# A change to a kernel

A Trainium2 kernel in raw Bass. Each change is traced through the code before it is run; then its result is given, and at the end why.

## The inputs

From the reference program:

~~~python
D_MODEL = 1024
BATCH = 1
SEQ = 256
DEPTH = 2
D_SSM = D_MODEL // 2
SSM_GROUP = 16
SSM_GROUPS = D_SSM // SSM_GROUP
SSM_STATE = 64
DT_MIN = 1e-3
DT_MAX = 1e-1
D_ATTN = D_MODEL - D_SSM
HEAD_DIM = 64
N_HEADS = D_ATTN // HEAD_DIM
MOBA_BLOCK = 256
MOBA_TOPK = 3
Q_CHUNK = 32
REL_BUCKETS = 32
REL_MAX_DIST = 128
CONV_WIDTH = 31
D_CONV = D_MODEL
FFN_HIDDEN = 2816
FFN_CONV_WIDTH = 3
N_EVEN = (DEPTH + 1) // 2
N_ODD = DEPTH // 2
EPS = 1e-6
_first_inputs = first_inputs
_narrow_inputs = first_inputs
GRID_W = 64
CTX_LEN = 256
N_MIXERS = 2
N_MLA = (DEPTH + 1) // 2
N_HYENA = DEPTH // 2
MLA_HEADS = 16
QK_NOPE = 64
QK_ROPE = 32
QK_DIM = QK_NOPE + QK_ROPE
V_HEAD = 64
Q_LORA = 512
KV_LORA = 256
ROPE_THETA = 10000.0
Q_BLOCK = 128
HY_BANDS = 16
HY_POS_DIM = 1 + 2 * HY_BANDS
HY_FILTER_HIDDEN = 64
HY_DECAY_SLOW = math.log(100.0) / 1.5
HY_DECAY_FAST = math.log(100.0) / 0.3
HY_FILTER_INIT = 0.02
D_FF = 2816
F32 = jnp.float32
_drawn_inputs = setup_inputs
def setup_inputs(seed=0):
    out = dict(first_inputs(seed))
    for name, value in second_inputs(seed + 1).items():
        if name != "x":
            out[name + "_2"] = value
    return out
def setup_inputs(seed=0):
    import zlib
    import numpy as np
    out = dict(_drawn_inputs(seed))
    spreads = {}
    factors = {'ctx_2': 8.0,
     'c_ctx_2': 8.0,
     'mod_b_2': 8.0,
     'norm_mix_g_2': 8.0,
     'norm_ffn_g_2': 22.964,
     'mla_w_dq_2': 8.0,
     'mla_g_q_2': 8.0,
     'mla_w_uq_2': 8.0,
     'mla_w_dkv_2': 6.514,
     'mla_g_kv_2': 8.0,
     'mla_w_uk_2': 8.0,
     'mla_w_uv_2': 6.418,
     'mla_w_o_2': 6.906,
     'hy_b_in_2': 8.0,
     'hy_conv_b_2': 8.0,
     'hy_f_b1_2': 4.041,
     'hy_f_freq1_2': 8.0,
     'hy_f_b2_2': 3.249,
     'hy_f_freq2_2': 8.0,
     'hy_decay_2': 4.539,
     'hy_b_out_2': 64.0,
     'ffn_conv_b_2': 61.019}
    for name, (base, spread) in spreads.items():
        noise = np.random.default_rng([zlib.crc32(name.encode()), seed]).standard_normal(out[name].shape)
        drawn = base * np.exp(spread * noise) if base else spread * noise
        out[name] = jnp.asarray(drawn.astype(out[name].dtype))
    for name, factor in factors.items():
        out[name] = (out[name] * factor).astype(out[name].dtype)
    return out
~~~

## The kernel

This version passes the check below. Parts that the changes do not touch are left out, as marked.

~~~python
import math
from contextlib import ExitStack
import numpy as np
import concourse.bass as bass
from concourse import mybir
F32 = mybir.dt.float32
F32R = mybir.dt.float32r
BF16 = mybir.dt.bfloat16
ALU = mybir.AluOpType
ACT = mybir.ActivationFunctionType
AX_X = mybir.AxisListType.X
P = 128
T = 256
D = 1024
DT = D // P
F = 2816
FT = F // P
# ... lines 18 to 27 left out
NOPE, ROPE, VH = 64, 32, 64
# ... lines 29 to 51 left out
def consts():
    t = np.arange(T)
    ident = np.eye(P, dtype=np.float32)
    half = ROPE // 2
# ... lines 56 to 98 left out
def weight_chunks(w):
# ... lines 100 to 105 left out
    for name, n in STREAM:
        if name.startswith("ffn"):
            f = ffn[int(name[3])]
            for part, c in ffn_order():
                yield tiled(f[part][256 * c:256 * c + 256]) if part == "down" else columns_of(f[part], c, 256)
            continue
        for c in range(n):
            if name == "glu":
                yield tiled(w["ssm_glu_w"][0])
            elif name == "cm_in":
                yield columns_of(w["cm_w_in"][0], (c % 2) * 4 + c // 2, 256)
            elif name == "dkv":
                yield tiled((dkv[:, :KVL], rotary)[c])
            elif name == "uq":
                yield tiled((uq[:, 8 * c:8 * c + 8, :NOPE] if c < 2 else uq[:, :, NOPE:]).reshape(QL, 512))
            elif name == "ukv":
                yield tiled(w[("mla_w_uk_2", "mla_w_uv_2")[c]][0])
            elif name == "hy_in":
                yield columns_of(w["hy_w_in_2"][0], HY[c], 256)
            else:
                key = {"ab_in": "ab_w_in", "ab_out": "ab_w_out", "cm_out": "cm_w_out", "dq": "mla_w_dq_2", "mla_out": "mla_w_o_2",
                       "hy_out": "hy_w_out_2"}[name]
                yield columns_of(w[key][0], c, 256)
# ... lines 129 to 155 left out
        self.sem, self.n = sem, 0
# ... lines 157 to 160 left out
def build(nc, A, out):
    with ExitStack() as ctx:
        def sb(name, shape, dt=F32):
            return ctx.enter_context(nc.sbuf_tensor(name, shape, dt))
        names = {}
        def sem(name):
            if name not in names:
                names[name] = ctx.enter_context(nc.semaphore(name))
            return names[name]
        raw = [sb(f"raw{i}", [P, CHUNK]) for i in range(SLOTS)]
# ... lines 171 to 177 stand in the diff
        par = sb("par", [P, PAR_ROWS])
        mod = sb("mod", [P, 5, 48])
        silu_c = sb("silu_c", [P, 24])
        gains = sb("gains", [P, 2, DT])
        std, rstd = sb("std", [P, T]), sb("rstd", [P, T])
        ident = sb("ident_sb", [P, P])
        ones = sb("ones", [P, P])
        zeros = sb("zeros", [P, 512], BF16)
        eps = sb("eps", [P, 1])
        ARENA = 20992
        arena = sb("arena", [P, ARENA])
        def at(off, *shape):
            n = int(np.prod(shape))
            assert off + n <= ARENA, (off, shape)
            v = arena[:, off:off + n]
            if len(shape) == 2:
                v = v.rearrange("p (a b) -> p a b", a=shape[0])
            if len(shape) == 3:
                v = v.rearrange("p (a b c) -> p a b c", a=shape[0], b=shape[1])
            return v
        HALF = DT // 2 * MOD_COLS
        START_SLOTS = 3
        mod_acc = [at(START_SLOTS * HALF + i * 2 * MOD_COLS, 2, MOD_COLS) for i in range(3)]
# ... lines 201 to 206 stand in the diff
        u_t, q_t, k_t = (at(4 * T * i, UT, T) for i in range(3))
        v_tok = at(3 * 4 * T, 2, HEADS * HD)
        PREP = 4 * 4 * T
# ... lines 210 to 221 left out
        padded = at(FREE, DT, T + TAPS - 1)
        sig = at(FREE + DT * (T + TAPS - 1), 2, T)
        mean = at(FREE + DT * (T + TAPS - 1) + 512, T)
# ... lines 225 to 236 left out
        ctx_t = at(FREE + 2048, DT, T)
# ... lines 238 to 253 left out
        hy_cols = sb("hy_cols", [P, 6])
        cols_ = sb("cols", [P, 23, 16])
        small = sb("small", [P, 32])
        g1b = sb("g1b", [P, DT])
        hy_window = hf[:].rearrange("p (a b) c -> p a (b c)", a=2)
        hy_fwd, hy_bwd = at(15360, D), at(16384, D)
        hy_tmp = at(11264 + 2 * T, T)[0:HY_HID, :]
        def mla_s(h, t):
            return hf[:].rearrange("p (a t b) c -> p a t (b c)", a=2, t=2)[:, h % 2, t, :]
        def mla_p(h):
# ... lines 264 to 270 stand in the diff
        Q = {}
        def chunks(name, n):
            Q[name] = sum(k for _, k in stream)
            stream.append((name, n))
        for _name, _count in STREAM:
            chunks(_name, _count)
        LAST_FFN = 3
# ... lines 278 to 280 left out
        hi_done, lo_done, chunk_done = sem("hi_done"), sem("lo_done"), sem("chunk_done")
# ... lines 282 to 285 left out
        for m in range(2 * 4 * MOD_BLOCKS):
# ... lines 287 to 289 left out
            two = late or stage == 3
            buf, landed = ((late_mod_w if late else mla_mod_w, mla_mod_landed) if two else (mod_w, mod_landed))
            key = (two, j % n)
# ... lines 293 to 300 left out
        def ffn_columns(f):
            if f < 2:
                return Q[f"ffn{f}"], [COL["ffn_dw_w"] + (3 * f + t) * FT for t in range(3)], None, COL["ffn_dw_b"] + f * FT, None
            w, b = COL["ffn_conv_w_2"] + (f - 2) * 6 * FT, COL["ffn_conv_b_2"] + (f - 2) * 2 * FT
            return Q[f"ffn{f}"], [w + 2 * t * FT + FT for t in range(3)], [w + 2 * t * FT for t in range(3)], b + FT, b
        def steps_before(f, s):
            return not isinstance(s, int) or f + s > 0
        block = ctx.enter_context(nc.Block())
        def column(name, k=0):
            return lambda t, n=1: par[:, COL[name] + 8 * k + t:COL[name] + 8 * k + t + n]
        def norm_of(src, g, l=None, sh=0, kt=DT, width=D, parts=(h_hi, h_lo)):
            return dict(src=src, kt=kt, width=width, g=g, l=l, sh=sh, parts=parts)
        q_parts = (h_hi[:, 0:QL // P, :], h_lo[:, 0:QL // P, :])
# ... lines 314 to 339 left out
        def _(sp):
            def load(q, i=None):
                s = q % SLOTS
                more = 0 if i is None else 6 * i
                if q >= SLOTS:
                    sp.wait_ge(hi_done, q - SLOTS + 1 + more)
                    sp.wait_ge(lo_done, q - SLOTS + 1 + more)
                src = A["stream"][bass.ds(q + more, 1)].rearrange("o p n -> (o p) n")
                sp.dma_start(raw[s][:], src).then_inc(raw_landed[s], 16)
            def load_mod(m, i=None):
                more = 0 if i is None else 6 * i
                buf, landed, _, n = MOD_HALF[m]
                if m >= n:
                    sp.wait_ge(sem("mod_used"), m - n + 1 + more)
                src = A["mod_stream"][bass.ds(m + more, 1)].rearrange("o p (k n) -> (o p) k n", k=DT // 2)
                sp.dma_start(buf, src).then_inc(landed, 16)
# ... lines 356 to 414 left out
            for name in ("dq", "dkv"):
                load_plain(name)
                if name == "dq":
                    sp.wait_ge(sem("mod_used"), 2 * MB[4])
                    sp.dma_start(ctx_t, A["ctx_t"].rearrange("p (k t) -> p k t", k=DT)).then_inc(sem("ctx_landed"), 16)
                    for n, dst in (("rope_cos", rope_cos), ("rope_sin", rope_sin), ("turn", turn_w)):
                        sp.dma_start(dst, A[n]).then_inc(sem("rope_landed"), 16)
# ... lines 422 to 434 left out
            for n, dst in (("dft", dft), ("idft", idft)):
                sp.dma_start(dst, A[n].rearrange("p (a b t) -> p a b t", a=2, b=2)).then_inc(sem("hy_landed"), 16)
# ... lines 437 to 449 left out
        def _(pool):
# ... lines 451 to 475 left out
            for j in range(ST):
# ... lines 477 to 485 left out
                nc.gpsimd.tensor_tensor(s_[:, 1, :], back_a[:, 1, :], back_b[:, 0, :], ALU.add).then_inc(sem("state_ready"), 1)
# ... lines 487 to 490 left out
        def _(act):
            nxt = [0]
            def hi(q, i=None):
                s = q % SLOTS
                act.wait_ge(raw_landed[s], LANDED[q] + (0 if i is None else 32 * i))
                if q >= SLOTS:
                    act.wait_ge(chunk_done, q - SLOTS + 1 + (0 if i is None else 6 * i))
                nc.scalar.activation(w_hi[s][:], raw[s][:], ACT.Copy).then_inc(hi_done, 1)
# ... lines 499 to 502 left out
            def square(n, p):
                nc.scalar.activation(tiles_of(sq, p), tiles_of(NORMS[n]["src"], p), ACT.Square).then_inc(sem("sq_ready"), 1)
# ... lines 505 to 556 left out
            for c in range(8):
                q = Q["ab_in"] + c
                act.wait_ge(chunk_done, q + 1)
                src = bank[4 + (FILL["ab_in"] + c) % 2][:].rearrange("p (a b) -> p a b", a=2)
                if c < 6:
                    dst = (u_t, q_t, k_t)[c // 2][:, (c % 2) * 2:(c % 2) * 2 + 2, :]
                else:
                    dst = v_tok[:, :, (c - 6) * 256:(c - 5) * 256]
# ... lines 565 to 567 left out
                nc.scalar.activation(dst, src, ACT.Copy).then_inc(bank_free, 1)
                hi_upto(q + 3)
            pT = [hf[:, 4 + 2 * i:6 + 2 * i, :] for i in range(2)]
            for h in range(HEADS):
# ... lines 572 to 578 left out
                nc.scalar.activation(pT[h % 2], bank[6][:].rearrange("p (a b) -> p a b", a=2), ACT.Copy).then_inc(sem("probs_t"), 1)
                act.wait_ge(sem("head_done"), h + 1)
                r = 64 * (h % 2)
                nc.scalar.activation(q_t[r:r + 64, h // 2, :], bank[7][r:r + 64, 0:T], ACT.Copy).then_inc(sem("att_out"), 1)
            act.wait_ge(sem("att_out"), HEADS)
            for p in range(2):
                nc.scalar.activation(tiles_of(h_hi, 2 + p), tiles_of(q_t, p), ACT.Copy).then_inc(sem("part_hi"), 1)
            for n in range(UT):
                act.wait_ge(sem("y_ready"), n + 1)
                nc.scalar.activation(y_ssm[:, n, :], y_ssm[:, n, :], ACT.Gelu_apprx_tanh).then_inc(sem("gelu_done"), 1)
                if n % 2:
                    act.wait_ge(sem("gelu_done"), n + 1)
                    nc.scalar.activation(tiles_of(a_hi, n // 2), tiles_of(y_ssm, n // 2), ACT.Copy).then_inc(sem("part_hi"), 1)
            q = Q["glu"]
            act.wait_ge(chunk_done, q + 1)
            for n in range(UT):
                c0 = COL["ssm_glu_b"] + n
                ins = nc.scalar.activation(u_t[:, n, :], half(4 + n // 2, n % 2), ACT.Sigmoid, bias=par[:, c0:c0 + 1])
                if n % 2:
                    ins.then_inc(bank_free, 1)
            for p in range(2):
                act.wait_ge(sem("ssm_out"), p + 1)
                nc.scalar.activation(tiles_of(h_hi, p), tiles_of(u_t, p), ACT.Copy).then_inc(sem("part_hi"), 1)
            hi_upto(q + 3)
            projection_norm("ab_out", 1)
            def filter_hidden(n):
                act.wait_ge(sem("hy_angle"), n + 1)
                nc.scalar.activation(hid[n], angle[0], ACT.Sin).then_inc(sem("hy_hid"), 1)
            def ffn(f):
                last, two = f == LAST_FFN, f >= 2
                q0, wb, wu, bb, bu_ = ffn_columns(f)
                center = 1 if two else 2
                done = f * (FT // 2)
                def step(s, q, i=None):
# ... lines 613 to 630 stand in the diff
                    act.wait_ge(sem("conv_done"), steps + 1)
                    nc.scalar.activation(gate_s, gate_c, ACT.Silu).then_inc(sem("silu_ready"), 1)
                    yield
                    act.wait_ge(sem("act_ready"), steps + 1)
                    nc.scalar.activation(slot_hi(q), act_f, ACT.Copy)\
                        .then_inc(sem("act_hi"), 1)
                    yield
                def slot_hi(q):
                    k = 2 * (((q - q0 + 1) // 3) % 2)
                    return a_hi[:, k:k + 2, :]
                def run(s, q, nq, i=None):
# ... lines 642 to 647 stand in the diff
                next(g)
                hi(q0 + 3)
# ... lines 650 to 657 stand in the diff
                    turns = 5
                with act.Fori(0, turns) as i:
                    run(2 * i + 1, q0 + 2, q0 + 5, i)
# ... lines 661 to 667 left out
            for p in range(4):
                q, fill = Q["cm_in"] + 2 * p, FILL["cm_in"] + 2 * p
                hi_upto(q + 3)
                act.wait_ge(chunk_done, q + 2)
                if p:
                    act.wait_ge(bank_free, fill)
                for e in range(2):
                    c0 = COL["cm_b_in"] + DT + 2 * p + e
                    ins = nc.scalar.activation(sig[:, e, :], half(4 + (fill + 1) % 2, e), ACT.Sigmoid, bias=par[:, c0:c0 + 1])
                ins.then_inc(sem("sig_ready"), 1)
                hi_upto(q + 4)
                for e in range(2):
                    for t in range(PE_TAPS):
# ... lines 681 to 683 left out
                        nc.scalar.activation(diag[n], ident[:], ACT.Copy, scale=par[:, c0:c0 + 1]).then_inc(sem("diag_ready"), 1)
# ... lines 685 to 701 left out
            def evacuate(name, n, dst):
                fill = FILL[name] + n
                nc.scalar.activation(dst, bank[4 + fill % 2][:].rearrange("p (a b) -> p a b", a=2), ACT.Copy).then_inc(bank_free, 1)
# ... lines 705 to 709 left out
            for c in range(2):
                act.wait_ge(chunk_done, Q["dq"] + c + 1)
# ... lines 712 to 716 left out
            act.wait_ge(chunk_done, Q["dkv"] + 1)
# ... lines 718 to 721 left out
            act.wait_ge(chunk_done, Q["dkv"] + 2)
# ... lines 723 to 738 left out
            for c in range(3):
                act.wait_ge(chunk_done, Q["uq"] + c + 1)
# ... lines 741 to 751 left out
            def kv_ready(n):
                if n % 8 == 7:
                    act.wait_ge(chunk_done, Q["ukv"] + n // 8 + 1)
# ... lines 755 to 780 left out
            def mla_result(h):
                act.wait_ge(sem("mla_head"), h + 1)
                r = 64 * (h % 2)
                nc.scalar.activation(q_head[r:r + 64, h - h % 2, :], bank[7][r:r + 64, 0:T], ACT.Copy).then_inc(sem("mla_out"), 1)
                if h % 4 == 3:
                    act.wait_ge(sem("mla_out"), h + 1)
                    nc.scalar.activation(tiles_of(h_hi, h // 4), attended(h // 4), ACT.Copy).then_inc(sem("part_hi"), 1)
            mla_exp(0)
            for h in range(MH):
                for t in range(2):
                    k = 8 * (h % 2) + 4 * t
                    act.wait_ge(sem("mla_recip"), 2 * h + t + 1)
                    ins = nc.scalar.activation(mla_s(h, t), mla_s(h, t), ACT.Copy, scale=small[:, k + 3:k + 4])
# ... lines 794 to 799 left out
                for e in range(2):
                    ins = nc.scalar.activation(mla_p(h)[:, 2 * e:2 * e + 2, :], bank[4 + e][:].rearrange("p (a b) -> p a b", a=2), ACT.Copy)
                ins.then_inc(sem("mla_probs_t"), 1)
                if h:
                    mla_result(h - 1)
            mla_result(MH - 1)
            projection_norm("mla_out", 11)
# ... lines 807 to 812 stand in the diff
                if j >= 2:
                    act.wait_ge(sem("hy_conv"), j - 1)
                for e in range(2):
                    c0 = COL["hy_b_in_2"] + 2 * c + e
                    ins = nc.scalar.activation(z_b[j % 2][:, e, :], half(4 + fill % 2, e), ACT.Identity, bias=par[:, c0:c0 + 1])
# ... lines 818 to 826 left out
                if j in HY_FILTER:
                    n = HY_FILTER.index(j)
                    act.wait_ge(sem("filter_done"), n + 1)
                    for part, dst in enumerate((f_re, f_im)):
                        for ft in range(2):
                            ins = nc.scalar.activation(dst[:, ft, 512 * n:512 * n + 512], bank[2 * part + ft][:], ACT.Copy)
                    ins.then_inc(sem("filter_ready"), 1)
                if j in HY_TURN:
                    n = HY_TURN.index(j)
                    act.wait_ge(sem("v_turned"), n + 1)
                    nc.scalar.activation(hy_v[:, :, 256 * n:256 * n + 256], bank[6 + n % 2][:].rearrange("p (a b) -> p a b", a=2), ACT.Copy)\
                        .then_inc(sem("hy_v_ready"), 1)
            for p in range(4):
                act.wait_ge(sem("hy_y_ready"), p + 1)
                nc.scalar.activation(tiles_of(h_hi, p), z_c[:, DT + 2 * p:DT + 2 * p + 2, :], ACT.Copy).then_inc(sem("part_hi"), 1)
# ... lines 842 to 845 left out
        def _(dve):
            chain = Count(sem("dve_chain"))
# ... lines 848 to 850 left out
            def lo(q, i=None):
                s = q % SLOTS
                dve.wait_ge(hi_done, q + 1 + (0 if i is None else 6 * i))
# ... lines 854 to 861 left out
            def mod_block(b, c0, i=None, merge=False):
                per = 0 if i is None else i
# ... lines 864 to 888 left out
                if merge:
                    chain_wait(last[1])
                    nc.vector.tensor_tensor(acc[:, 0, :], acc[:, 0, :], acc[:, 1, :], ALU.add).then_inc(sem("mod_used"), 1)
            more = [0]
            def chain_wait(n):
                dve.wait_ge(chain.sem, n + more[0])
# ... lines 895 to 902 left out
            def reduce_angle(dst, src, tmp):
                two_pi = 2 * np.pi
                hi_ = 6.28125
# ... lines 906 to 975 left out
                        ins = nc.vector.scalar_tensor_tensor(hf[:, k, :], v["src"][:, k, :], gain(k), rstd[:], ALU.mult, ALU.mult)
# ... lines 977 to 1021 left out
            def y_out(n):
                c0 = COL["ssm_d"] + n
                dve.wait_ge(sem("ssm_y_done"), 4 * n + 4)
                nc.vector.scalar_tensor_tensor(y_ssm[:, n, :], u_t[:, n, :], par[:, c0:c0 + 1], bank[4 + n % 2][:, 0:T],
                                               ALU.mult, ALU.add).then_inc(sem("y_ready"), 1)
            def head(h):
# ... lines 1028 to 1034 left out
                nc.vector.scalar_tensor_tensor(s, bank[3][:].rearrange("p (a b) -> p a b", a=2), HD ** -0.5,
                                               sq[:, 2 * (h % 4):2 * (h % 4) + 2, :], ALU.mult, ALU.add).then_inc(sem("scores_used"), 1)
# ... lines 1037 to 1049 left out
            def part_lower(n, dst, src, up):
                dve.wait_ge(sem("part_hi"), n)
                nc.vector.tensor_tensor(dst, src, up.bitcast(F32), ALU.subtract).then_inc(sem("part_ready"), 1)
            for p, n in enumerate(PART["attention"]):
                part_lower(n, tiles_of(h_lo, 2 + p), tiles_of(q_t, p), tiles_of(h_hi, 2 + p))
# ... lines 1055 to 1059 left out
            for p, n in enumerate(PART["ssm"]):
                part_lower(n, tiles_of(h_lo, p), tiles_of(u_t, p), tiles_of(h_hi, p))
            lo_upto(Q["glu"] + 3)
            def add_to_x(name, l, g):
                for c in range(4):
                    dve.wait_ge(chunk_done, Q[name] + c + 1)
                    for e in range(2):
                        k = 2 * c + e
                        ins = nc.vector.scalar_tensor_tensor(x[:, k, :], half(4 + (FILL[name] + c) % 2, e), mod[:, l, g + k:g + k + 1],
                                                             x[:, k, :], ALU.mult, ALU.add)
# ... lines 1070 to 1075 left out
            def filter_angle(n):
                dve.wait_ge(sem("hy_mlp"), n + 1)
                if n:
                    dve.wait_ge(sem("hy_hid"), 1)
                link(nc.vector.tensor_scalar(angle[1], bank[6][0:HY_HID, 0:T], hy_cols[0:HY_HID, 2 * n:2 * n + 1],
                                             hy_cols[0:HY_HID, 2 * n + 1:2 * n + 2], ALU.add, ALU.mult))
                reduce_angle(angle[0], angle[1], hy_tmp).then_inc(sem("hy_angle"), 1)
            def ffn(f, l, b0, c0):
                last, two = f == LAST_FFN, f >= 2
                q0, wb, wu, _, _ = ffn_columns(f)
                done = f * (FT // 2)
                def taps(dst, b, w, s):
                    n = [None, None]
                    shifts = ((0, 1), (2, -1)) if two else ((1, 1), (0, 2))
                    for k, (tap, d) in enumerate(shifts):
# ... lines 1091 to 1097 stand in the diff
                    return ins
# ... lines 1099 to 1115 stand in the diff
                    yield
                    dve.wait_ge(sem("act_hi"), steps + 1)
                    k = 2 * (((q - q0 + 1) // 3) % 2)
                    nc.vector.tensor_tensor(a_lo[:, k:k + 2, :], act_f, a_hi[:, k:k + 2, :].bitcast(F32), ALU.subtract)\
                        .then_inc(sem("act_lo"), 1)
                    yield
                def run(s, q, nq, i, blocks):
# ... lines 1123 to 1128 stand in the diff
                            mod_block(b0 + blocks[k], c0, i, merge=True)
                g = step(0, q0)
                next(g)
                lo(q0 + 3)
# ... lines 1133 to 1140 stand in the diff
                with dve.Fori(0, turns) as i:
                    more[0] = per_turn * i
                    run(2 * i + 1, q0 + 2, q0 + 5, i, {0: 0, 2: 1})
# ... lines 1144 to 1146 left out
                more[0] = 0
# ... lines 1148 to 1151 left out
                if b0 is not None:
                    mod_block(b0 + 15, c0, merge=True)
                for k in range(DT):
                    if k < DT - 2:
                        dve.wait_ge(sem("down_done"), 3 * f + k // 2 + 1)
                    else:
                        dve.wait_ge(chunk_done, q0 + 33)
                    ins = nc.vector.scalar_tensor_tensor(x[:, k, :], half(k // 2, k % 2), mod[:, l, 40 + k:41 + k], x[:, k, :],
                                                         ALU.mult, ALU.add)
                    if k % 2:
                        ins.then_inc(sem("x_ready"), 1)
                if b0 is not None:
# ... lines 1164 to 1169 left out
            def bias_to_x(name, l):
                link(nc.vector.tensor_tensor(g1b[:], mod[:, l, 16:24], columns(name), ALU.mult))
                for k in range(DT):
                    ins = nc.vector.tensor_scalar(x[:, k, :], x[:, k, :], g1b[:, k:k + 1], None, ALU.add)
# ... lines 1174 to 1183 left out
            def add_taps(p):
                dve.wait_ge(sem("diag_used"), 2 * PE_TAPS * (p + 1))
                h_ = hf[:, 2 * p:2 * p + 2, :]
                nc.vector.tensor_tensor(h_, h_, bank[p % 3][:].rearrange("p (a b) -> p a b", a=2), ALU.add).then_inc(sem("conv_out"), 1)
            for p in range(4):
# ... lines 1189 to 1191 left out
                for e in range(2):
                    k = 2 * p + e
                    c0 = COL["cm_b_in"] + k
                    ins = nc.vector.scalar_tensor_tensor(padded[:, k, TAPS - 1:], half(4 + fill % 2, e), par[:, c0:c0 + 1], sig[:, e, :],
                                                         ALU.add, ALU.mult)
# ... lines 1197 to 1231 left out
            for p in range(4):
                dve.wait_ge(sem("ln_silu"), p + 1)
                link(nc.vector.tensor_copy(tiles_of(h_hi, p), tiles_of(hf, p)))
                nc.vector.tensor_tensor(tiles_of(h_lo, p), tiles_of(hf, p), tiles_of(h_hi, p).bitcast(F32), ALU.subtract).then_inc(sem("h_ready"), 1)
            dve.wait_ge(sem("ctx_mod_done"), CTX_BLOCKS)
            link(nc.vector.tensor_tensor(mod[:, 2, 0:16], bank[3][:, 0:16], par[:, COL["mod_b_2"]:COL["mod_b_2"] + 16], ALU.add))
# ... lines 1238 to 1255 left out
            nc.vector.tensor_tensor(k_pe[:, 1, :], k_pe[:, 1, :], q_p[:, 0, :], ALU.add).then_inc(sem("k_pe_ready"), 1)
# ... lines 1257 to 1268 left out
            nc.vector.tensor_tensor(q_p, q_p, q_raw, ALU.add).then_inc(sem("q_pe_ready"), 1)
# ... lines 1270 to 1277 left out
            def mla_lower(p):
                part_lower(PART["mla_out"][p], tiles_of(h_lo, p), attended(p), tiles_of(h_hi, p))
# ... lines 1280 to 1291 left out
            mod_out(4, MB[4] + MOD_BLOCKS, "mod_b_2", 48)
            add_to_x("mla_out", 3, 16)
            norm(11)
            lo_upto(Q["mla_out"] + 6)
# ... lines 1296 to 1301 stand in the diff
                dve.wait_ge(sem("filter_ready"), 2)
                part = slice(512 * n, 512 * n + 512)
                for ft in range(2):
                    fr, fi = f_re[:, ft, part], f_im[:, ft, part]
# ... lines 1306 to 1314 left out
                    ins = nc.vector.tensor_tensor(y_im[:, ft, part], p2, p3, ALU.add)
# ... lines 1316 to 1319 left out
            for j, c in enumerate(HY):
# ... lines 1321 to 1327 left out
                for tap, d in ((1, 0), (0, 1), (2, -1)):
                    for e in range(2):
                        k = 2 * c + e
                        w = par[:, cw + 24 * tap + k:cw + 24 * tap + k + 1]
                        if tap == 1:
                            ins = nc.vector.tensor_scalar(z_c[:, k, :], zb[:, e, :], w, par[:, cb + k:cb + k + 1], ALU.mult, ALU.add)
                        else:
                            chain_wait(n[e])
                            o, i_ = (z_c[:, k, 1:], zb[:, e, 0:T - 1]) if d > 0 else (z_c[:, k, 0:T - 1], zb[:, e, 1:])
                            ins = nc.vector.scalar_tensor_tensor(o, i_, w, o, ALU.mult, ALU.add)
# ... lines 1338 to 1344 left out
                if j in HY_TAPS:
# ... lines 1346 to 1355 left out
                    nc.vector.tensor_tensor(hy_s[:, t, :], hy_fwd, hy_bwd, ALU.add)
                    nc.vector.tensor_tensor(hy_d[:, t, :], hy_fwd, hy_bwd, ALU.subtract).then_inc(sem("filter_taps"), 1)
            bias_to_x("hy_b_out_2", 4)
            def hy_lower(p):
                part_lower(PART["hy_out"][p], tiles_of(h_lo, p), z_c[:, DT + 2 * p:DT + 2 * p + 2, :], tiles_of(h_hi, p))
# ... lines 1361 to 1382 left out
        def _(pe):
# ... lines 1384 to 1395 left out
            def mod_turn(b, column, i=None, parts=2):
                ring = sums_of(b)
                pe.wait_ge(sem("mod_used"), 2 * b + 2 + (0 if i is None else 6 * i))
# ... lines 1399 to 1423 left out
            def chunk_ready(q, i=None):
                pe.wait_ge(lo_done, q + 1 + (0 if i is None else 6 * i))
            def w_at(q, k, kt, c0, n=P):
                s, w = q % SLOTS, CHUNK // kt
                return w_hi[s][:, k * w + c0:k * w + c0 + n], w_lo[s][:, k * w + c0:k * w + c0 + n]
            def feature_chunk(q, fill, kt, hh, hl, staged=None, order=None):
# ... lines 1430 to 1432 left out
                for n in range(tiles):
# ... lines 1434 to 1436 left out
                    for j, k in enumerate(order):
                        if staged is not None and n == 0 and j % 2 == 0:
                            pe.wait_ge(staged[0], staged[1][j // 2])
                        ins = three(half(bb, n % 2), w_at(q, k, kt, n * P), (hh[:, k, :], hl[:, k, :]), j == 0, j == kt - 1)
                ins.then_inc(chunk_done, 1)
# ... lines 1442 to 1452 left out
            for c in range(6, 8):
# ... lines 1454 to 1461 left out
                ins.then_inc(chunk_done, 1)
                late_turn(c - 1)
            late_turn(7)
            def bu(j):
# ... lines 1466 to 1468 left out
                for e in range(2):
                    ins = nc.tensor.matmul(half(j % 3, e), b_turned[r, e, j // 4, :], u_t[r, j // 4, :], start=True, stop=True)
# ... lines 1471 to 1480 left out
            def scores(h):
# ... lines 1482 to 1484 left out
                for t in range(2):
                    ins = nc.tensor.matmul(half(3, t), q_t[r, h // 2, t * P:(t + 1) * P], k_t[r, h // 2, :], start=True, stop=True)
# ... lines 1487 to 1519 left out
            def filter_layer(n):
                if n:
                    pe.wait_ge(sem("hy_hid"), 1)
                else:
                    pe.wait_ge(sem("hy_net_landed"), 16 * 7)
                nc.tensor.matmul(bank[6][0:HY_HID, 0:T], hy_w[n], (pos, hid[0])[n], start=True, stop=True).then_inc(sem("hy_mlp"), 1)
            def ffn(f, b0):
                q0 = Q[f"ffn{f}"]
# ... lines 1528 to 1534 stand in the diff
                        if j == 0:
                            pe.wait_ge(sem("conv_done"), done + s) if steps_before(f, s) else None
                        else:
                            pe.wait_ge(sem("act_ready"), done + s) if steps_before(f, s) else None
                        for n in range(2):
                            for k in range(DT):
                                if staged is not None and j + n == 0 and k % 2 == 0:
                                    pe.wait_ge(staged[0], staged[1][k // 2])
                                ins = three(half(4 + j, n), w_at(q + j, k, DT, n * P), (h_hi[:, k, :], h_lo[:, k, :]), k == 0, k == DT - 1)
                        ins.then_inc(chunk_done, 1)
                def down(s, q, i=None, last=False):
                    chunk_ready(q, i)
# ... lines 1547 to 1551 left out
                    for k, n in order:
                        ins = three(half(n // 2, n % 2), w_at(q, k, 2, n * P), (a_hi[:, k0 + k, :], a_lo[:, k0 + k, :]),
                                    False, last and k == 1, skip_group_check=True)
                        if last and k == 1 and n % 2 and n < DT - 1:
# ... lines 1556 to 1563 stand in the diff
                        up_gate(s, q, i)
                        if b0 is not None and e:
                            mod_turn(b0 + 1, 9 * i + 3, i, parts=1)
                        down(s - 1, q + 2, i)
                        if b0 is not None:
                            mod_turn(b0 + 2 * e, 9 * i + 6 * e, i, parts=1)
                down(10, q0 + 32, last=True)
                if b0 is not None:
# ... lines 1572 to 1581 left out
            def conv_taps(p):
# ... lines 1583 to 1585 left out
                for e in range(2):
                    for t in range(PE_TAPS):
                        n, t0 = e * PE_TAPS + t, TAPS - PE_TAPS + t
                        pe.wait_ge(sem("diag_ready"), 2 * PE_TAPS * p + n + 1)
                        nc.tensor.matmul(half(p % 3, e), diag[n], padded[:, 2 * p + e, t0:t0 + T], start=(t == 0),
# ... lines 1591 to 1599 left out
            for p in range(4):
                for c in range(2 * p, 2 * p + 2):
                    feature_chunk(Q["cm_in"] + c, FILL["cm_in"] + c, DT, h_hi, h_lo, staged=None if c else h_of(2))
# ... lines 1603 to 1619 left out
            for c in range(2):
                feature_chunk(Q["dq"] + c, FILL["dq"] + c, DT, h_hi, h_lo, staged=None if c else h_of(6))
# ... lines 1622 to 1624 left out
            for c in range(2):
# ... lines 1626 to 1633 left out
                ins.then_inc(chunk_done, 1)
# ... lines 1635 to 1640 left out
            for c in range(3):
                feature_chunk(Q["uq"] + c, FILL["uq"] + 2 * c, QL // P, h_hi, h_lo, staged=None if c else h_of(8))
# ... lines 1643 to 1645 left out
            for b in range(2):
                for e in range(2):
                    ins = nc.tensor.matmul(half(b, e), turn_w, q_raw[:, 2 * b + e, :], start=True, stop=True)
                ins.then_inc(sem("q_turned"), 1)
            pe.wait_ge(sem("h_ready"), H[11])
            for c in range(2):
                q = Q["ukv"] + c
                chunk_ready(q)
                for n in range(8):
                    fill = FILL["ukv"] + 8 * c + n
                    pe.wait_ge(bank_free, fill - 1)
                    for k in range(KVL // P):
                        hh, hl = (kv_part(v)[:, k].rearrange("p a b -> p (a b)") for v in (a_hi, a_lo))
                        if c == 0:
                            ins = three(bank[4 + fill % 2][:], w_at(q, k, KVL // P, n * P), (hh, hl), k == 0, k == 1)
                        else:
                            tok = slice((n // 2) * P, (n // 2 + 1) * P)
                            ins = three(bank[4 + fill % 2][:], w_at(q, k, KVL // P, (n % 2) * 512, 512), (hh[:, tok], hl[:, tok]),
                                        k == 0, k == 1, swap=True)
                    ins.then_inc(chunk_done if n == 7 else sem("kv_filled"), 1)
# ... lines 1666 to 1698 left out
                if h:
                    mla_values(h - 1)
            mla_values(MH - 1)
# ... lines 1702 to 1707 stand in the diff
                if j in HY_TAPS:
                    t = HY_TAPS.index(j)
                    pe.wait_ge(sem("hy_hid"), 2)
# ... lines 1711 to 1741 left out
            for c in range(4):
# ... lines 1743 to 1745 left out
                for e in range(2):
                    k = 2 * c + e
                    for part, y in enumerate((y_re, y_im)):
                        for ft in range(2):
                            ins = nc.tensor.matmul(half(4 + fill % 2, e), y[:, ft, k * P:(k + 1) * P], idft[:, part, ft, :],
# ... lines 1751 to 1755 left out
def kernel(**inputs):
# ... lines 1757 to 1761 left out
    for name, a in list(laid_out(w).items()) + list(consts().items()):
        a = np.ascontiguousarray(a)
        arrays["in_" + name] = a
        A[name] = nc.dram_tensor("in_" + name, a.shape, mybir.dt.from_np(a.dtype), kind="ExternalInput").ap()
# ... lines 1766 to 1769 left out
~~~

## The check

Each version is built for the chip and then run in the instruction-level simulator with its race detector on. The run must end, and the outputs must be finite and agree with the reference within bounds. A version can fail by a data race, a semaphore race, a deadlock, NaN or inf, wrong values, a read of memory that it has not written, or a refusal by the build. The simulator fills memory that was never written with NaN and refuses most reads of bytes that still belong to an earlier tile.

## Change 1, to the kernel above

~~~diff
--- before.py
+++ after.py
@@ -171,7 +171,8 @@
         w_hi = [sb(f"w_hi{i}", [P, CHUNK], F32R) for i in range(SLOTS)]
         w_lo = [sb(f"w_lo{i}", [P, CHUNK], F32R) for i in range(SLOTS)]
         x = sb("x", [P, DT, T])
-        h_hi, h_lo = sb("h_hi", [P, DT, T], F32R), sb("h_lo", [P, DT, T], F32R)
+        h_both = sb("h_both", [P, 2, DT, T], F32R)
+        h_hi, h_lo = h_both[:, 0], h_both[:, 1]
         a_hi, a_lo = sb("a_hi", [P, DT, T], F32R), sb("a_lo", [P, DT, T], F32R)
         hf = sb("hf", [P, DT, T])
         sq = sb("sq", [P, DT, T])
@@ -201,6 +202,7 @@
         ffn0 = START_SLOTS * HALF + 3 * 2 * MOD_COLS
         gate_c, up_c, gate_s, act_f = (at(ffn0 + 512 * i, 2, T) for i in range(4))
         FREE = ffn0 + 4 * 512
+        gate_z, up_z = (at(FREE + 512 * i, 2, T) for i in range(2))
         mod_w = [at((0 if i < START_SLOTS else FREE - START_SLOTS * HALF) + i * HALF, DT // 2, MOD_COLS) for i in range(MOD_SLOTS)]
         e_re, e_im = at(FREE, ST, T), at(FREE + ST * T, ST, T)
         TAIL = FREE + 2 * ST * T
@@ -264,7 +266,8 @@
             return sq[:, 4 * (h % 2):4 * (h % 2) + 4, :]
         def kv_part(v):
             return v[:, 0:4, :].rearrange("p (a b) c -> p a b c", a=2)
-        bank = [ctx.enter_context(nc.psum_tensor(f"bank{i}", [P, 512], F32)) for i in range(8)]
+        banks = ctx.enter_context(nc.psum_tensor("banks", [P, 8, 512], F32))
+        bank = [banks[:, i] for i in range(8)]
         def half(b, e):
             return bank[b][:, e * T:(e + 1) * T]
         stream = []
@@ -613,18 +616,26 @@
                     more = 0 if i is None else 6 * i
                     steps = done + s
                     act.wait_ge(chunk_done, q + 1 + more)
+                    if two:
+                        sums = (f - 2) * (FT // 2) + s + 1
+                        nc.scalar.activation(gate_z, banks[:, 4:6, 0:T], ACT.Copy).then_inc(sem("gate_copied"), 1)
+                        yield
+                        act.wait_ge(sem("gate_sum"), sums)
                     for e in range(2):
-                        ins = nc.scalar.activation(gate_c[:, e, :], half(4, e), ACT.Identity,
+                        ins = nc.scalar.activation(gate_c[:, e, :], gate_z[:, e, :] if two else half(4, e), ACT.Identity,
                                                    scale=par[:, bass.ds(wb[center] + 2 * s + e, 1)],
                                                    bias=par[:, bass.ds(bb + 2 * s + e, 1)])
                     ins.then_inc(sem("tap_ready"), 1)
+                    if two:
+                        act.wait_ge(chunk_done, q + 2 + more)
+                        nc.scalar.activation(up_z, banks[:, 6:8, 0:T], ACT.Copy).then_inc(sem("up_copied"), 1)
                     yield
                     if two:
-                        act.wait_ge(chunk_done, q + 2 + more)
+                        act.wait_ge(sem("up_sum"), sums)
                         if steps_before(f, s):
                             act.wait_ge(sem("act_ready"), steps)
                         for e in range(2):
-                            ins = nc.scalar.activation(up_c[:, e, :], half(5, e), ACT.Identity,
+                            ins = nc.scalar.activation(up_c[:, e, :], up_z[:, e, :], ACT.Identity,
                                                        scale=par[:, bass.ds(wu[center] + 2 * s + e, 1)],
                                                        bias=par[:, bass.ds(bu_ + 2 * s + e, 1)])
                         ins.then_inc(sem("up_tap_ready"), 1)
@@ -642,6 +653,8 @@
                     g = step(s, q, i)
                     for k in range(3):
                         next(g)
+                        if two and k == 2:
+                            next(g)
                         if nq + k < NQ or i is not None:
                             hi(nq + k, i)
                 g = step(0, q0)
@@ -650,8 +663,8 @@
                 next(g)
                 hi(q0 + 4)
                 next(g)
-                if f == 2:
-                    filter_hidden(1)
+                if two:
+                    next(g)
                 if last:
                     turns = 4
                 else:
@@ -807,6 +820,7 @@
             filter_hidden(0)
             ffn(2)
             norm_x(12, 12)
+            filter_hidden(1)
             for j, c in enumerate(HY):
                 q, fill = Q["hy_in"] + j, FILL["hy_in"] + j
                 act.wait_ge(chunk_done, q + 1)
@@ -1091,7 +1105,8 @@
                         for e in range(2):
                             if k:
                                 chain_wait(n[e])
-                            o, src = (dst[:, e, d:], half(b, e)[:, 0:T - d]) if d > 0 else (dst[:, e, 0:T - 1], half(b, e)[:, 1:T])
+                            v = b[:, e, :] if two else half(b, e)
+                            o, src = (dst[:, e, d:], v[:, 0:T - d]) if d > 0 else (dst[:, e, 0:T - 1], v[:, 1:T])
                             ins = nc.vector.scalar_tensor_tensor(o, src, par[:, bass.ds(w[tap] + 2 * s + e, 1)], o, ALU.mult, ALU.add)
                             if not k:
                                 n[e] = chain.on(ins)
@@ -1099,17 +1114,26 @@
                 def step(s, q, i=None):
                     more_q = 0 if i is None else 6 * i
                     steps = done + s
+                    if two:
+                        sums = (f - 2) * (FT // 2) + s + 1
+                        dve.wait_ge(sem("gate_copied"), sums)
+                        nc.vector.tensor_tensor(gate_z, gate_z, banks[:, 4:6, T:2 * T], ALU.add).then_inc(sem("gate_sum"), 1)
+                        yield
                     dve.wait_ge(sem("tap_ready"), steps + 1)
-                    taps(gate_c, 4, wb, s).then_inc(sem("conv_done"), 1)
+                    taps(gate_c, gate_z if two else 4, wb, s).then_inc(sem("conv_done"), 1)
+                    if two:
+                        dve.wait_ge(sem("up_copied"), sums)
+                        nc.vector.tensor_tensor(up_z, up_z, banks[:, 6:8, T:2 * T], ALU.add).then_inc(sem("up_sum"), 1)
                     yield
                     value = bank[5][:].rearrange("p (a b) -> p a b", a=2)
                     if two:
                         dve.wait_ge(sem("up_tap_ready"), (f - 2) * (FT // 2) + s + 1)
-                        taps(up_c, 5, wu, s).then_inc(sem("up_done"), 1)
+                        taps(up_c, up_z, wu, s).then_inc(sem("up_done"), 1)
                         value = up_c
                         dve.wait_ge(sem("up_done"), (f - 2) * (FT // 2) + s + 1)
                     dve.wait_ge(sem("silu_ready"), steps + 1)
-                    dve.wait_ge(chunk_done, q + 2 + more_q)
+                    if not two:
+                        dve.wait_ge(chunk_done, q + 2 + more_q)
                     if steps_before(f, s):
                         dve.wait_ge(sem("act_hi"), steps)
                     nc.vector.tensor_tensor(act_f, value, gate_s, ALU.mult).then_inc(sem("act_ready"), 1)
@@ -1123,6 +1147,8 @@
                     g = step(s, q, i)
                     for k in range(3):
                         next(g)
+                        if two and k == 2:
+                            next(g)
                         if nq + k < NQ or i is not None:
                             lo(nq + k, i)
                         if b0 is not None and k in blocks:
@@ -1133,8 +1159,8 @@
                 next(g)
                 lo(q0 + 4)
                 next(g)
-                if f == 2:
-                    filter_angle(1)
+                if two:
+                    next(g)
                 turns = 4 if last else 5
                 start = chain.n
                 per_turn = (8 if two else 4) + (3 * 7 if b0 is not None else 0)
@@ -1296,6 +1322,7 @@
             filter_angle(0)
             ffn(2, 3, None, None)
             norm(12)
+            filter_angle(1)
             cw, cb = COL["hy_conv_w_2"], COL["hy_conv_b_2"]
             def product(n):
                 dve.wait_ge(sem("spectrum"), n + 1)
@@ -1528,7 +1555,27 @@
                 done = f * (FT // 2)
                 for b in range(4):
                     nc.tensor.matmul(bank[b][:], zeros[:, 0:P], zeros[:], start=True, stop=False, skip_group_check=True)
+                def wide(s, q, i=None, staged=None):
+                    for j in range(2):
+                        chunk_ready(q + j, i)
+                        if steps_before(f, s):
+                            pe.wait_ge(sem(("gate_sum", "up_sum")[j]), (f - 2) * (FT // 2) + s)
+                        elif j:
+                            pe.wait_ge(sem("hy_angle"), 1)
+                        for n in range(2):
+                            b = bank[4 + 2 * j + n]
+                            for k in range(DT):
+                                if staged is not None and j + n == 0 and k % 2 == 0:
+                                    pe.wait_ge(staged[0], staged[1][k // 2])
+                                hi_, lo_ = w_at(q + j, k, DT, n * P)
+                                nc.tensor.matmul(b.rearrange("p (a b) -> p a b", a=2), hi_, h_both[:, :, k, :], start=k == 0, stop=False,
+                                                 skip_group_check=True)
+                                ins = nc.tensor.matmul(b[:, T:2 * T], lo_, h_hi[:, k, :], start=False, stop=k == DT - 1,
+                                                       skip_group_check=True)
+                        ins.then_inc(chunk_done, 1)
                 def up_gate(s, q, i=None, staged=None):
+                    if f >= 2:
+                        return wide(s, q, i, staged)
                     more = 0 if i is None else 6 * i
                     for j in range(2):
                         chunk_ready(q + j, i)
@@ -1556,8 +1603,6 @@
                             ins.then_inc(sem("down_done"), 1)
                     ins.then_inc(chunk_done, 1)
                 up_gate(0, q0, staged=h_of(FFN_NORM[f]))
-                if f == 2:
-                    filter_layer(1)
                 with pe.Fori(0, 5) as i:
                     for e in range(2):
                         s, q = 2 * i + 1 + e, q0 + 2 + 3 * e
@@ -1702,6 +1747,7 @@
             projection("mla_out", 11, part_of("mla_out"))
             filter_layer(0)
             ffn(2, None)
+            filter_layer(1)
             norm_sum(12)
             for j in range(len(HY)):
                 feature_chunk(Q["hy_in"] + j, FILL["hy_in"] + j, DT, h_hi, h_lo, staged=None if j else h_of(12))
~~~

### Trace

1. Hunks in order.
 - `h_both` [P,2,DT,T] replaces separate `h_hi`/`h_lo`, which become views.
 - `gate_z`, `up_z`: arena at FREE and FREE+512, 512 words each.
 - `banks` [P,8,512] replaces eight PSUM tensors; `bank[i]` is a view.
 - ACT `step`: for `two`, copies of banks 4:6 and 6:8 columns 0:T, semaphores `gate_copied`, `up_copied`, waits on `gate_sum`, `up_sum`, one more yield.
 - ACT `run` and prologue: one more `next(g)`; `filter_hidden(1)` moves behind `norm_x(12, 12)`.
 - DVE `taps`: source is `gate_z`/`up_z`. DVE `step`: adds columns T:2T, increments `gate_sum`, `up_sum`; the `chunk_done` wait q+2 goes for `two`.
 - DVE `run` and prologue: one more `next(g)`; `filter_angle(1)` moves behind `norm(12)`.
 - PE: `wide` for f >= 2 writes banks 4,5 (gate) and 6,7 (up); `filter_layer(1)` moves behind `ffn(2, None)`.

2. Operand legality. `banks` takes 8 × 2048 = 16384 bytes per partition, exactly PSUM. The wide matmul moves 2 × 256 = 512 columns into one 2 KiB bank, the stated maximum. The DVE add has `gate_z` in SBUF and one PSUM input; the Trainium skill's PSUM page allows at most one PSUM tensor input, and its errata page says one instruction may read several banks. Partition stays dim 0 everywhere. No objection arises here.

3. Arithmetic in `wide`. For k=0, `start=k == 0` overwrites all 512 columns with w_hi·h_hi | w_hi·h_lo; the second matmul adds w_lo·h_hi on columns T:2T with `start=False`. Over k=0..7 the left half holds hi·hi and the right half both cross terms. ACT copies the left, DVE adds the right. The sum is the three-product result, and gate banks 4,5 map to e=0,1 through `banks[:, 4:6, ...]`.

4. Do the generators run to their end? ACT `two` yields: copy; gate_c with up copy; up_c and Silu; act_hi: four. `run` gives 3 + 1. The prologue has three `next(g)` plus `if two: next(g)`. DVE yields: sum; taps with up sum; product; act_lo: four, same calls. For f<2 both stay at three. Counts agree.

5. Semaphore counts. f=2: `sums` = s+1, running 1..11; f=3: 11+s+1 = 12..22. `gate_copied`, `gate_sum`, `up_copied`, `up_sum` each rise by one per step, 11 per ffn. Step f=2,s=0: copy→1, sum→1. Middle s=5: 6. Last f=3,s=10: 22. The DVE chain gains no links from the plain adds: two per `taps`, two `taps` per step, 8 per two-step turn, as `per_turn` has it.

6. Reuse of `gate_z`. ACT's next copy could overwrite it while DVE taps read; ACT has passed `act.wait_ge(sem("conv_done"), steps + 1)` before Silu in the earlier step, which covers the taps. `up_z`: ACT passes `act_ready` ≥ steps+1 before act_hi, and DVE signals `act_ready` only after waiting `up_done`. DVE reading its own sum goes through `gate_sum` → ACT → `tap_ready`, and `up_sum` → `up_tap_ready`. All ordered.

7. Can the new order deadlock? The prologue calls `hi(q0+3)`, `hi(q0+4)` fit three slots. ACT phase B in a turn waits `chunk_done` q+2, whose weights q+1 were split in the earlier step. `hi(nq+1)` then needs about that same chunk. DVE needs `up_copied` after `conv_done`, and ACT issues the up copy with no wait on `conv_done`. No cycle: PE's up needs only the preceding `up_sum`. The moved filter calls run PE `filter_layer(1)` (needs `hy_hid` 1), then `norm_sum(12)`, DVE `norm(12)` then angle, ACT `norm_x` then Sin; acyclic as well.

8. PSUM reuse inside the steps. PE at step s waits `gate_sum` ≥ (f-2)·11+s before banks 4,5. This covers the DVE read of step s-1 and, through `gate_copied`, the ACT read. `up_sum` does likewise for banks 6,7. f=2,s=1: waits for 1. f=3,s=0: waits for 11. f=2,s=0: waits for 0, which is no wait.

9. What does f=2,s=0 overwrite? Banks 4,5: `add_to_x("mla_out", ...)` reads them, then `norm(11)` produces the h that `staged=h_of(FFN_NORM[f])` awaits; ordered. Bank 7: `mla_result` read it before mla_out's parts existed, and ACT's `norm_std(11)` read it before `norm(11)` produced the staged h; ordered. Bank 6: PE runs `filter_layer(0)` just before `ffn(2, None)`, writing `bank[6][0:HY_HID, 0:T]`, and DVE `filter_angle(0)` reads `bank[6][0:HY_HID, 0:T]`.

10. Which line holds bank 6? The diff has `elif j: pe.wait_ge(sem("hy_angle"), 1)`. The guard is `if steps_before(f, s)`, with `return not isinstance(s, int) or f + s > 0`. For f=2, s=0: f+s = 2 > 0, so True. `wide` is entered only for f >= 2, so the `elif` is never emitted. PE emits `wait_ge(up_sum, 0)` instead, satisfied at once.

11. Does some other wait order it? `chunk_ready(q0+1)` wants `lo_done` ≥ q0+2. DVE's order is `norm(11)`, `lo_upto(Q["mla_out"] + 6)`, `filter_angle(0)`, `ffn(2, ...)`. The first split inside `ffn` is `lo(q0 + 3)`, so q0..q0+2 were split before `filter_angle(0)`. The staged h waits are at j=0 and come from `norm(11)`, also earlier. `hy_mlp` goes from PE to DVE only. `hy_hid` is now awaited by PE after `ffn(2)`. Thus nothing from the DVE read of bank 6 reaches PE before its `start=True` write to bank 6. The 32 gate matmuls in between give time, not order.

12. Was it safe before? The up chunk then used bank 5; bank 6 was touched next by `filter_layer(1)`, which waits `hy_hid` ≥ 1, following the angle. The new write is the first without such a chain.

13. Remaining: what lies at FREE..FREE+1023 in ffn 2 and 3 and where `up_c`, `hid`, `angle`, `pos` live is in omitted lines; undecidable. `filter_layer(1)` after ffn(2) writes bank 6 behind `down(10, ...)`, whose operands follow the last up sum.

14. Weighing: the unordered pair on bank 6, PE write of chunk q0+1 in ffn(2) against the DVE read in `filter_angle(0)`, holds on every schedule as a missing order. Values would probably stay right by timing, since DVE reads early, so a race report is the expected first failure. The forecast is a data race.

Verdict before the run: it fails with a data race (chance of passing: 8 in 100).

### Result

The version failed with a data race.

~~~text
PsumBankConflict: PSUM bank conflict (core 0): PE WRITE(banks) and the earlier DVE READ(banks) both use PSUM bank 6, partitions 0-31, and nothing orders them: the earlier instruction is DVE instruction #1514 and engine PE is only synchronized with DVE instructions through #1512.
Prior Instruction I-6717 : DVE TensorScalarPtr wait:S[hy_mlp]>=1 out=[dt.float32@arena_set+11520:[[20992, 64], [1, 256]]] in=[dt.float32@banks_set+3072:[[4096, 64], [1, 256]], dt.float32@hy_cols_set:[[6, 64], [1, 1]], dt.float32@hy_cols_set+1:[[6, 64], [1, 1]]] op0=AluOpType.add reverse0=False op1=AluOpType.mult reverse1=False apply_transpose=False is_tensor_scalar_addr=False is_scalar_tensor_tensor=False is_tensor_tensor_scan=False negate_second_output=False  update:S[dve_chain]++1
Current Instruction I-11966 :  PE Matmult wait:S[up_sum]>=0 out=[dt.float32@banks_set+3072:[[4096, 128], [1, 512]]] in=[dt.float32r@h_both_set:[[4096, 128], [2048, 2], [1, 256]], dt.float32r@w_hi0_set:[[2048, 128], [1, 128]]] start_tensor_calc=True stop_tensor_calc=False tile_size=(128, 128) tile_position=(0, 0) 
~~~

## Trying a fix

Steps 9 to 11 found it: PE I-11966, the first up matmul of ffn(2), waits only up_sum>=0 and writes bank 6, while DVE #1514 (I-6717), the read in filter_angle(0), lies past #1512. The first step of ffn(2) must wait hy_angle outside the dead elif.

~~~diff
--- before.py
+++ after.py
@@ -1561,5 +1561,5 @@
                         if steps_before(f, s):
                             pe.wait_ge(sem(("gate_sum", "up_sum")[j]), (f - 2) * (FT // 2) + s)
-                        elif j:
+                        if j and f == 2 and isinstance(s, int):
                             pe.wait_ge(sem("hy_angle"), 1)
                         for n in range(2):
~~~

The hy_angle increment follows the linked read of bank 6, so PE cannot write that bank early. No cycle appears: filter_angle(0) needs only filter_layer(0), which PE issued before. The second increment follows the counted one on DVE. Loop steps are not plain integers, so the wait occurs once. The remaining risk is an overlap of gate_z and up_z with arena tiles placed on left-out lines, or another conflict that the first one hid. Chance of passing: 77 in 100.

The patched version passed the check.

The run confirms that a real `hy_angle` wait closes the race with no deadlock; the patched version was not run on a chip. It cures the fault. The up chunk's overlap with the end of `filter_angle(0)` goes. "must" is too strong: a wait, before that write, for another increment that follows the read, such as `hy_hid` ≥ 1, serves as well. "linked read" rests on the left-out lines of `link` and `reduce_angle`.

## Why change 1 failed

The rule, on the Trainium skill's PSUM page, is that accesses by different engines to one bank × quadrant must be ordered, whatever bytes they touch. A wait for 0 supplies no order.

Before the change the up chunk used bank 5, and bank 6 was next rewritten by `filter_layer(1)`, after a wait on `hy_hid`, which follows `hy_angle`.

A chip has no such order either: a late DVE read could collide or see matmul sums. How often was not run.

The trace in hindsight. The trace's forecast of a data race was right. Step 10 decided it by evaluating the guard as 2 > 0; step 11 excluded the other waits and step 12 found the lost protection. These deciding steps hold.

Recounted: 2·8·2 = 32 gate matmuls, sums 1..11 and 12..22, chain links 8 per turn.

The three slots in step 7, the reach of `lo_upto` in step 11 and the waits behind `down(10, ...)` in step 13 rest on left-out lines. The pass of the patched version settles for the simulator step 13's doubt about FREE..FREE+1023, and the generator counts and deadlock question of steps 4 and 7. Step 14's "Values would probably stay right by timing" was not run.

Step 13 is wrong that the place of `up_c` is in omitted lines: the diff prints `gate_c, up_c, gate_s, act_f = (at(ffn0 + 512 * i, 2, T) for i in range(4))`, which puts it at ffn0+512, below FREE. Step 7's "PE's up needs only the preceding `up_sum`" leaves out `chunk_ready(q + j, i)`, which waits on `lo_done`.

To carry over. When a change moves a matmul output into another PSUM bank, list the last reads and writes that other engines make in the same quadrants of that bank, and evaluate the guard of each wait that should order them with the real first-trip numbers; a wait for 0 orders nothing.
